# A change to a kernel

A Trainium2 kernel in raw Bass. Each change is traced through the code before it is run; then its result is given, and at the end why.

## The inputs

From the reference program:

~~~python
D_MODEL = 2048
BATCH = 1
SEQ = 256
DEPTH = 1
DEC_BATCH = 8
DEC_SEQ = 8
PAST_LEN = 2048
PAGE_SIZE = 128
LRU_WIDTH = D_MODEL // 2
LRU_BLOCKS = 16
LRU_BLOCK = LRU_WIDTH // LRU_BLOCKS
LRU_C = 8.0
CONV_WIDTH = 4
DN_HEAD_DIM = 128
DN_HEADS = (D_MODEL // 2) // DN_HEAD_DIM
DN_DK = DN_HEAD_DIM
DN_DV = DN_HEAD_DIM
DN_QK = DN_HEADS * DN_DK
DN_VW = DN_HEADS * DN_DV
DN_CHUNK = 64
POOL_WIDTH = D_MODEL // 2
POOL_WINDOWS = (2, 4, 8, 16)
POOL_GROUPS = 4
POOL_GROUP = POOL_WIDTH // POOL_GROUPS
POOL_BUF = 15
D_FF = 4 * D_MODEL
EPS = 1e-6
IN_SPLITS = (LRU_WIDTH, LRU_WIDTH, DN_QK, DN_QK, DN_VW, DN_VW, DN_HEADS, DN_HEADS, POOL_WIDTH, D_MODEL, D_MODEL, D_MODEL)
D_IN = sum(IN_SPLITS)
kernel_name = 'hybrid_rglru_deltanet_pool_step'
~~~

The reference program's inputs, by name, type and shape:

~~~text
x_prompt: float32 [1, 256, 2048]
x_sample: float32 [8, 8, 2048]
state_lru_h: float32 [1, 8, 1024]
state_lru_conv: float32 [1, 8, 3, 1024]
state_dn_s: float32 [1, 8, 8, 128, 128]
state_dn_conv: float32 [1, 8, 3, 3072]
state_pool: float32 [1, 8, 15, 1024]
norm_mix: float32 [1, 2048]
w_in: float32 [1, 2048, 13328]
lru_conv_w: float32 [1, 4, 1024]
lru_conv_b: float32 [1, 1024]
lru_gate_a_w: float32 [1, 16, 64, 64]
lru_gate_a_b: float32 [1, 1024]
lru_gate_x_w: float32 [1, 16, 64, 64]
lru_gate_x_b: float32 [1, 1024]
lru_lambda: float32 [1, 1024]
dn_conv_w: float32 [1, 4, 3072]
dn_a_log: float32 [1, 8]
dn_dt_bias: float32 [1, 8]
dn_norm_w: float32 [1, 128]
pool_w: float32 [1, 4, 256, 256]
pool_scale: float32 [1, 1024]
w_br_lru: float32 [1, 1024, 2048]
w_br_dn: float32 [1, 1024, 2048]
w_br_pool: float32 [1, 1024, 2048]
w_out: float32 [1, 2048, 2048]
norm_mlp: float32 [1, 2048]
w_up: float32 [1, 2048, 8192]
w_down: float32 [1, 8192, 2048]
norm_final: float32 [2048]
~~~

## The kernel

This version passes the check below. Parts that the changes do not touch are left out, as marked.

~~~python
from contextlib import ExitStack
import numpy as np
import concourse.bass as bass
from concourse import mybir
ALU = mybir.AluOpType
ACT = mybir.ActivationFunctionType
F32 = mybir.dt.float32
F32R = mybir.dt.float32r
P = 128
D = 2048
NP, DB, DT = 256, 8, 8
NS = DB * DT
N = NP + NS
W = D // 2
FF = 4 * D
KD, KW = D // P, W // P
# ... lines 17 to 27 left out
C_MIX, C_MLP, C_FIN, C_CW = 0, KD, 2 * KD, 3 * KD
# ... lines 29 to 45 left out
class Chain:
    def __init__(self, eng, sem):
        self.eng, self.sem, self.n, self.loop = eng, sem, 0, None
    def link(self, ins):
        ins.then_inc(self.sem, 1)
        self.n += 1
        if self.loop is None:
            self.eng.wait_ge(self.sem, self.n)
        else:
            it, start, first, per = self.loop
            self.eng.wait_ge(self.sem, it * per + (self.n - first * per))
# ... lines 57 to 63 left out
def cols(t, index, width, lo=0, n=None, rows=P):
# ... lines 65 to 68 left out
def build(nc, A):
    with ExitStack() as ctx:
# ... lines 71 to 77 left out
        LO = nc.alloc_sbuf_tensor_at("lo", [P, RING * TILE], F32R, offset=at_raw)
        XH, XL = sb("x_hi", KD * N, F32R), sb("x_lo", KD * N, F32R)
        OH, OL = sb("o_hi", KW * N, F32R), sb("o_lo", KW * N, F32R)
        MG = sb("merged", KD * N)
        at_qkv = place[0]
        QKV = sb("qkv", 24 * N)
        SCR = sb("scratch", 24 * N)
        at_end = place[0]
        MH = nc.alloc_sbuf_tensor_at("merged_hi", [P, KD * N], F32R, offset=at_qkv + 4 * KD * N)
        ML = nc.alloc_sbuf_tensor_at("merged_lo", [P, KD * N], F32R, offset=at_qkv + 8 * KD * N)
        assert at_qkv + 12 * KD * N == at_end
        X2 = QKV[:, 0:KD * N]
        V0 = 16 * N
        PRM = sb("params", NPAR)
        R = sb("rms_scale", N)
# ... lines 93 to 99 left out
        ident, ones = sb("ident", P), sb("ones", P)
# ... lines 101 to 109 left out
        def scr(lo, n, rows=P):
# ... lines 111 to 116 left out
        SQ8, SQA = MG[:, 0:8 * N], MG[:, 0:2 * N]
        GQ = (G2, G2, G2, MG[:, 14 * N:16 * N])
# ... lines 119 to 144 left out
        T0, T1, T2 = RT[0], RT[1], scr(17 * N, N)
        SQB, TOK = QKV[:, 16 * N:18 * N], scr(18 * N, 5 * 4)
        tokens = ((P, 0), (P, P), (NS, 2 * P))
        MB = [ctx.enter_context(nc.psum_tensor(f"main{i}", [P, 512], F32)) for i in range(4)]
        AX = [ctx.enter_context(nc.psum_tensor(f"aux{i}", [P, 512], F32)) for i in range(4)]
        def sem(name):
            return ctx.enter_context(nc.semaphore(name))
        raw_full = [sem(f"raw_full{i}") for i in range(RING)]
        hi_ready = sem("hi_ready")
        lo_ready, tile_used, evacuated = sem("lo_ready"), sem("tile_used"), sem("evacuated")
        (const_loaded, conv_in_loaded, ones_ready, masks_ready, xhi_ready, xlo_ready, sq_used, var_ready, sqrt_ready) = map(sem, (
            "const_loaded", "conv_in_loaded", "ones_ready", "masks_ready", "xhi_ready", "xlo_ready", "sq_used", "var_ready",
            "sqrt_ready"))
        x_loaded = [sem(f"x_loaded{i}") for i in range(8)]
        sqx_ready, sqx_pool, sqx_sum = sem("x_squares"), sem("x_squares_pool"), sem("x_squares_sum")
        prefix_ready, tail_copied, conv_ready, th_ready, qkv_ready = map(sem, (
            "prefix_ready", "tail_copied", "conv_ready", "th_ready", "qkv_ready"))
        (row_a, row_b, row_c, row_d, row_e, row_f, row_g, row_psum, row_cols, row_beg, qk_sq) = map(sem, (
            "row_abs", "row_exp", "row_one_plus", "row_ln", "row_decay", "row_decay_exp", "row_gamma", "row_psum",
            "row_cols", "row_exp_cols", "qk_sq"))
        (gw_loaded, gates_psum, gate_tanh, la_ready, a_ready, m_ready, root_ready, h_ready, lho_copied,
         gsq_ready, gin_ready, gth_ready) = map(sem, (
            "gw_loaded", "gates_psum", "gate_tanh", "log_a_ready", "a_ready", "one_minus_a2", "root_ready",
            "h_ready", "lho_copied", "gelu_sq", "gelu_in", "gelu_tanh"))
        of_ready, ohi_ready, o_ready = sem("of_ready"), sem("ohi_ready"), sem("o_ready")
        gate_ready, merged_ready, mhi_ready, mlo_ready = map(sem, (
            "gate_ready", "merged_ready", "merged_hi_ready", "merged_lo_ready"))
        (rm_ready, bc_psum, dt_ready, dt_exp, dtm_ready, qg_ready, khat_ready, vt_ready, tok_psum, tok_scaled,
         lt_ready, xt_psum, x_ready, y_psum, y_ready, z_psum, uw_psum, w0_ready, s1_psum, s1_ready, ws_ready,
         w1_psum, w_ready, fin_psum, dn_done, ss_loaded, ss_stored) = map(sem, (
            "dn_rows", "dn_bcast_psum", "dn_decay_in", "dn_decay_exp", "dn_decay_masked", "dn_qg", "dn_khat",
            "dn_v_copied", "dn_tok_psum", "dn_tok_scaled", "dn_lt", "dn_xt_psum", "dn_x", "dn_y_psum", "dn_y",
            "dn_z_psum", "dn_uw_psum", "dn_w0", "dn_s1_psum", "dn_s1", "dn_ws", "dn_w1_psum", "dn_w", "dn_fin_psum",
            "dn_done", "dn_state_loaded", "dn_state_stored"))
        pool_loaded, pfx_ready, ptail_copied, d_ready, py_psum = map(sem, (
            "pool_loaded", "pool_prefix", "pool_tail", "pool_d", "pool_psum"))
        osq_ready, o_ss_psum, ro_ready, zm_ready, zb_psum, zr_tanh = map(sem, (
            "o_sq", "o_ss_psum", "o_scale_rows", "z_rows", "z_bcast", "z_tanh"))
        x2_loaded, sq2_ready, sq2_used, sq2_sum, xh2_ready, xg2_ready = map(sem, (
            "residual_loaded", "sq2_ready", "sq2_used", "sq2_sum", "xh2_ready", "xg2_ready"))
        hf_ready, hm_ready, out_ready = map(sem, ("relu2_hi", "relu2_lo", "out_ready"))
# ... lines 186 to 191 stand in the diff
        @block.sync
        def _(sp):
            def load_x(i):
                sp.dma_start(MG[:, 2 * i * N:2 * (i + 1) * N], A["x"][:, 2 * i * N:2 * (i + 1) * N]) \
                    .then_inc(x_loaded[i], 16)
            def load(n0, per, it, j, w, row, col):
                n = n0 + it * per + j
                slot = n % RING
                if n >= RING:
                    sp.wait_ge(tile_used, n + 1)
                rows = w[row:row + 512] if isinstance(row, int) else w[bass.ds(row, 512)]
                src = rows[:, col:col + 256] if isinstance(col, int) else rows[:, bass.ds(col, 256)]
                sp.dma_start(RAW[:, slot * TILE:(slot + 1) * TILE].rearrange("p (b c) -> p b c", b=4),
                             src.rearrange("(b p) c -> p b c", p=P)).then_inc(raw_full[slot], 16)
            def first(j):
                load(0, 8, 0, j, A["w_in"], j // 2 * 512, Q0 + j % 2 * 256)
            def qkv(it):
                for j in range(8):
                    load(QKV_N, 8, it, j, A["w_in"], j % 4 * 512, it * 512 + (Q0 + j // 4 * 256))
            def lru(it):
                for j in range(8):
                    load(LRU_N, 8, it, j, A["w_in"], j % 4 * 512, it * 256 + (XL0, GL0)[j // 4])
            def gated(it, n0, name):
                for s in range(2):
                    for j in range(4):
                        load(n0, 12, it, 6 * s + j, A["w_in"], j * 512, it * 512 + (G0[name] + s * 256))
                    for j in range(2):
                        load(n0, 12, it, 6 * s + 4 + j, A["w_back"], BACK[name] + j * 512, it * 512 + s * 256)
            load_x(0)
            first(0)
            load_x(1)
            first(1)
            for i in (2, 3):
                load_x(i)
            for j in (2, 3):
                first(j)
            for i in (4, 5, 6, 7):
                load_x(i)
            for j in (4, 5, 6, 7):
                first(j)
            for j in range(2):
                slot = (BA_N + j) % RING
                sp.wait_ge(tile_used, BA_N + j + 1)
                sp.dma_start(RAW[:, slot * TILE:(slot + 1) * TILE].rearrange("p (b c) -> p b c", b=8),
                             A["w_in"][j * 1024:(j + 1) * 1024, BA0:BA0 + P]
                             .rearrange("(b p) c -> p b c", p=P)).then_inc(raw_full[slot], 16)
            for it in range(1, 6):
                qkv(it)
            for it in range(0, 4):
                lru(it)
            for it in range(0, 4):
                gated(it, GPL_N, "lru")
            for j in range(16):
                load(POOL_N, 16, 0, j, A["w_in"], j % 4 * 512, U0 + j // 4 * 256)
            for it in range(0, 4):
                gated(it, GPP_N, "pool")
            for j in range(16):
                load(Z_N, 16, 0, j, A["w_in"], j % 4 * 512, Z0 + j // 4 * 256)
            for it in range(0, 4):
                gated(it, GPD_N, "dn")
            for it in range(0, 4):
                for j in range(8):
                    load(OUT_N, 8, it, j, A["w_back"], j % 4 * 512, it * 512 + j // 4 * 256)
            for it in range(8):
                for j in range(16):
                    load(MLP_N, 32, it, j, A["w_up"], j % 4 * 512, it * 1024 + j // 4 * 256)
# ... lines 258 to 265 stand in the diff
        @block.gpsimd
        def _(pool):
            ch = Chain(pool, pool_step)
            pool.memset(ones[:], 1.0).then_inc(ones_ready, 1)
            def select(t, pattern, base, mult, op=ALU.is_ge, fill=0.0):
                ch.link(pool.affine_select(out=t, in_=t, compare_op=op, fill=fill, base=base,
                                           pattern=pattern, channel_multiplier=mult))
            pool.memset(EONE[:], 0.0)
            pool.memset(PAD[0][:, 0:CW - 1], 0.0)
            pool.memset(PAD[1][:, 0:CW - 1], 0.0)
            pool.memset(ident[:], 0.0)
            pool.memset(MASKI[:], 1.0)
            pool.memset(LM[:], 1.0)
            pool.memset(M1T[:], 1.0)
            pool.memset(BM[:], 1.0)
            pool.memset(RS[:].bitcast(F32), 0.0)
            pool.memset(SELS[:].bitcast(F32), 0.0)
            pool.memset(ID2[:], 0.0)
            pool.memset(SEG, 1.0)
            pool.memset(SMALL[:, 0:2], 1.0)
            for g in range(GROUPS):
                pool.memset(RC[:, 16 * g:16 * (g + 1)], 1.0 / (2 << g))
            ch.link(pool.memset(F16[:], 0.0))
            pool.memset(EONE[:, 15:16], 1.0)
            ch.link(pool.memset(SELS[0:8, 0:P].bitcast(F32), 1.0))
            ch.link(pool.memset(SELS[32:40, 0:P].bitcast(F32), 1.0))
            for g in range(GROUPS):
                for t in range((2 << g) - 1):
                    pool.memset(RC[:, 16 * g + t:16 * g + t + 1], 1.0 / (t + 1))
            pool.memset(SEG[:, 0:NP:P], 0.0)
            pool.memset(SEG[:, NP:N:DT], 0.0)
            pool.memset(SMALL[0:HEADS, 0:1], float(P) ** -0.5)
            select(ident[:], [[-1, P]], 0, 1, ALU.not_equal, 1.0)
            select(SMALL[:, 1:2], [[0, 1]], -HEADS, 1)
            for c in range(2):
                select(MASKI[:, c * P:(c + 1) * P], [[1, P]], 0, -1)
            select(MASKI[:, NP:N], [[1, NS]], 0, -1)
            select(MASKI[:, NP:N], [[-DT, DB], [0, DT]], 0, 1)
            select(MASKI[:, NP:N], [[DT, DB], [0, DT]], DT - 1, -1)
            select(BM[:], [[-DT, DB]], 0, 1)
            select(BM[:], [[DT, DB]], DT - 1, -1)
# ... lines 307 to 336 left out
            for r in (0, 32):
# ... lines 338 to 340 left out
                ins = pool.tensor_tensor(ID2[r:r + 16, :], ident[r:r + 16, r:r + 8], ident[r:r + 16, r + 8:r + 16],
# ... lines 342 to 432 left out
            for g in range(GROUPS):
                if g:
                    pool.wait_ge(d_ready, g)
                    pool.wait_ge(ptail_copied, g)
                for m in range(2):
                    c = 2 * g + m
                    ins = pool.tensor_copy(samples[m][:, :, 0:PB],
                                           PI[:, c * 120:(c + 1) * 120].rearrange("p (b t) -> p b t", b=DB))
                ins.then_inc(pfx_ready, 1)
                pool.wait_ge(pfx_ready, g + 1)
                pool.wait_ge(evacuated, POOL_T + 2 * g + 2 + BANKS)
                for m in range(2):
                    c = 2 * g + m
                    pool.tensor_copy(PO[:, c * 135:c * 135 + PB], ups[:, m, NP:NP + PB])
                    ins = pool.tensor_copy(
                        PO[:, c * 135 + PB:(c + 1) * 135].rearrange("p (b t) -> p b t", b=DB),
                        samples[m][:, :, DT:DT + PB])
                ins.then_inc(ptail_copied, 1)
            pool.wait_ge(ptail_copied, GROUPS)
            pool.dma_start(A["pool_out"], PO).then_inc(out_stored, 16)
            pool.wait_ge(out_stored, 48)
            pool.wait_ge(o_ready, 8)
            rows(4)
            half(4)
            pool.wait_ge(ro_ready, 1)
            for s in range(4):
                if s:
                    pool.wait_ge(zb_psum, s)
                for m in range(2):
                    h = 2 * s + m
                    ins = pool.tensor_scalar(ZRM[m], RS[:, 0:N].bitcast(F32), ID2[:, h:h + 1], None, ALU.mult)
                ins.then_inc(zm_ready, 1)
            pool.wait_ge(o_ready, 12)
            pool.dma_start(X2, A["x"]).then_inc(x2_loaded, 16)
            pool.wait_ge(mlo_ready, 8)
            for n in (*range(1, 8), *range(9, 15)):
                pool.wait_ge(sq2_ready, n)
                if n > 1:
                    pool.wait_ge(sq2_used, n - 1)
                acc = SQA if n < 8 else SQB
                if n in (1, 9):
# ... lines 474 to 479 stand in the diff
            for j in range(tiles):
                split(n0, per, it, j)
                for step in after.get(j + 1, ()):
                    step()
        def walk_ahead(split, n0, per, it, tiles, after):
            split(n0, per, it, 0)
            for j in range(tiles):
                if j + 1 < tiles:
                    split(n0, per, it, j + 1)
                for step in after.get(j + 1, ()):
                    step()
        def lru_steps(step, it):
            return {pos: [lambda k=k: step(it, k) for k in ks]
                    for pos, ks in ((3, (0,)), (4, (1,)), (5, (2, 3)), (6, (4,)), (7, (5, 6, 7)))}
        def qkv_steps(rms, silu, rows):
            steps = {0: [rms], 1: [lambda: silu(0)], 4: [lambda: silu(1)]}
            for s in range(2, 11):
                steps[4 * s - 1] = [lambda s=s: silu(s)]
            for i, part in enumerate((0, 1, 6, 2, 4, 5)):
                steps[10 + 4 * i] = [lambda part=part: rows(part)]
            return steps
        def down_tile(d):
            return 16 + d // 2 * 4 + 2 + d % 2
        def dn_place(k, peeled):
            if peeled:
                after = (0, 6, 11, 14, 17, 21, 24, 28, 30, 33, 35, 38, 40, 43, 45, 48, 51, 54, 59)[k]
                return 5 + after // 8, after % 8
            if k < 6:
                return ((1, 7), (2, 5), (3, 7), (4, 2), (4, 5), (4, 7))[k]
            return (5 + (k - 6) // 2, (3, 7)[k % 2]) if k < 18 else (11, 6)
        def dn_steps(step, h, late):
            steps = {}
            for k in range(19):
                pos = dn_place(k, False)[0] + 4
                if (pos > 12) == late:
                    steps.setdefault(pos - 12 * late, []).append(lambda k=k: step(h, k))
            return steps
        @block.scalar
        def _(act):
            ch = Chain(act, act_step)
            act.dma_start(PRM[:], A["params"]).then_inc(const_loaded, 16)
            act.dma_start(LH0[:], A["lru_h0"]).then_inc(const_loaded, 16)
            def split(n0, per, it, j):
# ... lines 523 to 526 left out
                act.activation(HI[:, slot * TILE:(slot + 1) * TILE], RAW[:, slot * TILE:(slot + 1) * TILE],
                               ACT.Copy).then_inc(hi_ready, 1)
# ... lines 529 to 534 left out
            for g in range(4):
# ... lines 536 to 538 left out
                for k in range(4 * g, 4 * g + 4):
                    if k % 2 == 0:
                        act.wait_ge(x_loaded[k // 2], 16)
                    act.activation(XH[:, k * N:(k + 1) * N], MG[:, k * N:(k + 1) * N], ACT.Copy,
                                   scale=PRM[:, C_MIX + k:C_MIX + k + 1]).then_inc(xhi_ready, 1)
                split(0, 8, 0, 2 * g + 1)
                for i in (2 * g, 2 * g + 1):
                    act.activation(QKV[:, 2 * i * N:2 * (i + 1) * N], MG[:, 2 * i * N:2 * (i + 1) * N],
# ... lines 547 to 550 left out
            def row_scalars(part):
# ... lines 552 to 562 left out
                if part == 3:
                    act.wait_ge(row_cols, 1)
                    for c, n in enumerate((P, P, NS)):
# ... lines 566 to 586 left out
            def qk_squares(i):
                if i == 0:
                    act.wait_ge(qkv_ready, 8)
                    act.wait_ge(xlo_ready, KD)
# ... lines 591 to 595 left out
            def lru_step(it, k):
# ... lines 597 to 618 left out
                elif k == 5:
                    act.wait_ge(of_ready, it + 1)
                    act.activation(cols(OH, it, 2 * N), GL, ACT.Copy).then_inc(ohi_ready, 1)
# ... lines 622 to 632 left out
            def dn_step(h, k):
                if k == 0:
# ... lines 635 to 638 left out
                    act.activation(VT, cols(QKV, h, N, V0), ACT.Copy).then_inc(vt_ready, 1)
                elif k == 1:
                    act.wait_ge(tok_psum, h + 1)
                    for c, n in enumerate((P, P, NS)):
                        act.activation(VB[0:n, c * P:(c + 1) * P], AX[2][0:n, c * P:(c + 1) * P], ACT.Copy,
                                       scale=cols(COL, h, 1, c * 56 + 16, 1, n))
                    for c, n in enumerate((P, P, NS)):
                        act.activation(KBG[0:n, c * P:(c + 1) * P], AX[3][0:n, c * P:(c + 1) * P], ACT.Copy,
                                       scale=cols(COL, h, 1, c * 56 + 48, 1, n))
                    for c, n in enumerate((P, P, NS)):
                        ins = act.activation(KDC[0:n, c * P:(c + 1) * P], AX[3][0:n, c * P:(c + 1) * P], ACT.Copy,
                                             scale=cols(COL, h, 1, c * 56 + 40, 1, n))
                    ins.then_inc(tok_scaled, 1)
                elif k == 15:
                    act.wait_ge(uw_psum, h + 1)
                    act.activation(W0, AX[0][:, 0:P], ACT.Copy)
                    act.activation(U12[:, 0:P], AX[0][:, P:2 * P], ACT.Copy)
                    act.activation(U12[0:NS, P:2 * P], AX[0][0:NS, 2 * P:3 * P], ACT.Copy)
                    act.activation(COMB[:, P:N], AX[1][:, P:N], ACT.Copy, scale=-1.0).then_inc(w0_ready, 1)
                elif k == 16:
                    act.wait_ge(s1_psum, h + 1)
                    act.activation(S1, AX[2][:, 0:P], ACT.Copy).then_inc(s1_ready, 1)
# ... lines 661 to 673 left out
            def pool_hi(g):
                act.wait_ge(of_ready, 4 + g + 1)
                act.activation(OH[:, 2 * g * N:2 * (g + 1) * N], DD, ACT.Copy).then_inc(ohi_ready, 1)
# ... lines 677 to 683 left out
            def z_gate(s):
# ... lines 685 to 687 left out
                act.activation(OH[:, 2 * s * N:2 * (s + 1) * N], O1, ACT.Copy).then_inc(ohi_ready, 1)
            walk(split, Z_N, 16, 0, 16, {**late(3, GPP_T, 4), 4: [o_squares], 6: [lambda: root(3)],
                                         8: [lambda: z_gate(0)], 12: [lambda: z_gate(1)], 16: [lambda: z_gate(2)]})
            def merged_hi(strip):
                act.wait_ge(merged_ready, strip + 1)
                act.activation(cols(MH, strip, 2 * N), cols(MG, strip, 2 * N), ACT.Copy, scale=0.5) \
# ... lines 694 to 702 left out
            def residual(s):
                act.wait_ge(evacuated, s * 2 + (OUT_T + 2 + BANKS))
                if not isinstance(s, int) or s:
                    act.wait_ge(sq2_used, s)
                act.activation(GS[:], cols(X2, s, 2 * N), ACT.Square).then_inc(sq2_ready, 1)
                for m in range(2):
                    ins = act.activation(cols(XH, s, 2 * N, m * N, N), cols(X2, s, 2 * N, m * N, N), ACT.Copy,
                                         scale=cols(PRM, s, 2, C_MLP + m, 1))
                ins.then_inc(xh2_ready, 1)
            def out(it, after):
                walk(split, OUT_N, 8, it, 8, {**after, 8: [lambda: residual(it * 2)]})
            out(0, late_dn(3))
            for it in range(1, 4):
                out(it, {4: [lambda: residual(it * 2 - 1)]})
            def relu2(it, s):
                act.wait_ge(evacuated, it * 24 + (MLP_T + 2 * s + 2 + BANKS))
                if not isinstance(it, int) or it * 4 + s:
                    act.wait_ge(hm_ready, it * 4 + s)
                ch.link(act.activation(HF, GS[:], ACT.Square))
                act.activation(OH[:, 2 * s * N:2 * (s + 1) * N], HF, ACT.Copy).then_inc(hf_ready, 1)
            def mlp(it, after):
                ups_ = {8 + 4 * s: [lambda s=s: relu2(it, s)] for s in range(4)}
                walk(split, MLP_N, 32, it, 32, {**ups_, **after})
            def last_squares(d):
                act.wait_ge(evacuated, 7 * 24 + MLP_T + 8 + 2 * d + 2 + BANKS)
                act.wait_ge(sq2_used, 8 + d)
                act.activation(GS[:], X2[:, 2 * d * N:2 * (d + 1) * N], ACT.Square).then_inc(sq2_ready, 1)
                if d < 6:
                    for c in (2 * d, 2 * d + 1):
                        ins = act.activation(MG[:, c * N:(c + 1) * N], X2[:, c * N:(c + 1) * N], ACT.Copy,
                                             scale=PRM[:, C_FIN + c:C_FIN + c + 1])
                    ins.then_inc(gained, 1)
            mlp(0, {4: [lambda: residual(7)], 6: [lambda: root(4)]})
            for it in range(1, 7):
                mlp(it, {})
            mlp(7, {down_tile(d) + 4: [lambda d=d: last_squares(d)] for d in range(6)})
            last_squares(6)
            act.activation(TOK[:, 16:17], ones[:, 0:1], ACT.Sqrt)
            for m in range(2):
                act.wait_ge(evacuated, 7 * 24 + MLP_T + 8 + 2 * 7 + m + 1 + BANKS)
                if m == 0:
                    act.wait_ge(last_summed, 1)
                act.activation(GS[:, m * N:(m + 1) * N], X2[:, (14 + m) * N:(15 + m) * N], ACT.Square) \
# ... lines 746 to 751 stand in the diff
            link = ch.link
            dve.sem_inc(lo_ready, RING)
            dve.sem_inc(evacuated, BANKS)
            def tt(out, a, b, op):
                return dve.tensor_tensor(out, a, b, op)
            def ts(out, a, s1, op0, s2=None, op1=None):
                return dve.tensor_scalar(out, a, s1, s2, op0, op1) if op1 is not None else \
                    dve.tensor_scalar(out, a, s1, None, op0)
            def stt(out, a, s, b, op0, op1):
                return dve.scalar_tensor_tensor(out=out, in0=a, scalar=s, in1=b, op0=op0, op1=op1)
            def split(n0, per, it, j):
                slot = (n0 + it * per + j) % RING
                dve.wait_ge(hi_ready, it * per + (n0 + j + 1))
                t = slice(slot * TILE, (slot + 1) * TILE)
                tt(LO[:, t], RAW[:, t], HI[:, t].bitcast(F32), ALU.subtract).then_inc(lo_ready, 1)
            def tile_done(n0, per, it, j):
                dve.wait_ge(tile_used, it * per + (n0 + j + 1 + RING))
            def rsqrt(n, ss, t0, t1, t2, out, inv_n, rows_scale=None):
                link(ts(t0, ss, inv_n, ALU.mult, EPS, ALU.add))
                dve.sem_inc(var_ready, 1)
                dve.wait_ge(sqrt_ready, n)
                link(dve.reciprocal(t1, t1))
                link(tt(t2, t1, t1, ALU.mult))
                link(tt(t2, t2, t0, ALU.mult))
                link(ts(t2, t2, -0.5, ALU.mult, 1.5, ALU.add))
                ins = tt(out, t1, t2, ALU.mult)
                if rows_scale is not None:
                    link(ins)
                    ins = ts(out, out, rows_scale, ALU.mult)
                return ins
            dve.wait_ge(const_loaded, 32)
            for lo, hi in ((C_CW, C_CW + 24 * CW), (C_GA, C_GX + KW), (C_DNW, C_DNW + 1)):
                ins = ts(PRM[:, lo:hi], PRM[:, lo:hi], 0.5, ALU.mult)
            link(ins)
            for g in range(4):
                split(0, 8, 0, 2 * g)
                for k in range(4 * g, 4 * g + 4):
                    dve.wait_ge(xhi_ready, k + 1)
                    c = slice(k * N, (k + 1) * N)
                    stt(XL[:, c], MG[:, c], PRM[:, C_MIX + k:C_MIX + k + 1], XH[:, c].bitcast(F32),
# ... lines 792 to 798 left out
            def rms_first():
                dve.wait_ge(sq_used, 1)
                link(rsqrt(1, AX[0][:, 0:N], T0, T1, T2, R[:], 1.0 / D))
            def beta_a():
                dve.wait_ge(masks_ready, 1)
                tile_done(BA_N, 2, 0, 1)
                link(tt(ROW[0], AX[3][0:16, 0:N], R[0:16, :], ALU.mult))
            def scaled(t, dst_prompt, dst_samples):
                b = MB[t % 4]
                tt(dst_prompt, b[:, 0:NP], R[:, 0:NP], ALU.mult)
                tt(dst_samples, b[:, NP:N].rearrange("p (b t) -> p b t", b=DB),
                   R[:, NP:N].rearrange("p (b t) -> p b t", b=DB), ALU.mult).then_inc(evacuated, 1)
# ... lines 811 to 846 left out
            def row_scalars(part):
# ... lines 848 to 867 left out
                elif part == 2:
# ... lines 869 to 876 left out
                    link(tt(sp_[:, NP:N].rearrange("p (b t) -> p b t", b=DB), g3,
                            g3[:, :, DT - 1:DT].to_broadcast([16, DB, DT]), ALU.subtract))
# ... lines 879 to 895 left out
                elif part == 3:
# ... lines 897 to 902 left out
                    for c, n in enumerate((P, P, NS)):
# ... lines 904 to 921 left out
            def lru_step(it, k):
# ... lines 923 to 949 left out
                elif k == 3:
                    tile_done(LRU_N, 8, it, 7)
                    for m in range(2):
                        tt(GL[:, m * N:(m + 1) * N], MB[2 + m][:, 0:N], R[:], ALU.mult).then_inc(evacuated, 1)
# ... lines 954 to 971 left out
            def gate(n0, t0, it, s):
                tile_done(n0, 12, it, 6 * s + 3)
                dve.wait_ge(evacuated, it * 8 + (t0 + 4 * s + BANKS))
                for m in range(2):
                    tt(GS[:, m * N:(m + 1) * N], MB[m][:, 0:N], R[:], ALU.mult).then_inc(evacuated, 1)
            def merge(n0, t0, g0, it, s, branch):
                tile_done(n0, 12, it, 6 * s + 5)
                dve.wait_ge(gate_ready, it * 2 + (g0 + s + 1))
                for m in range(2):
                    dst = GS[:, m * N:(m + 1) * N] if branch else cols(MG, it, 4 * N, (2 * s + m) * N, N)
# ... lines 982 to 986 left out
                sums = cols(MG, it, 4 * N, 2 * s * N, 2 * N)
# ... lines 988 to 997 left out
            def dn_step(h, k):
                if k == 0:
                    dve.wait_ge(bc_psum, h + 1)
                    for c, (n, lo, hi) in enumerate(((P, 0, P), (P, P, 2 * P), (NS, NP, N))):
# ... lines 1002 to 1007 left out
                elif k == 1:
# ... lines 1009 to 1013 left out
                    m = M1T[:, None, :].to_broadcast([P, 2, P])
# ... lines 1015 to 1017 left out
                    idb = ident[:, None, :].to_broadcast([P, 2, P])
                    tt(XT[:, 0:NP].rearrange("p (c i) -> p c i", c=2), idb,
                       YY[:, 0:NP].rearrange("p (c i) -> p c i", c=2), ALU.subtract)
                    tt(XT[0:NS, NP:N], ident[0:NS, 0:NS], YY[0:NS, NP:N], ALU.subtract).then_inc(lt_ready, 1)
# ... lines 1022 to 1027 left out
                elif k < 15 and k % 2:
# ... lines 1029 to 1031 left out
                    ins = tt(YY[:, 0:NP].rearrange("p (c i) -> p c i", c=2),
                             AX[1][:, 0:NP].rearrange("p (c i) -> p c i", c=2),
                             m[:, None, :].to_broadcast([P, 2, P]), ALU.mult)
# ... lines 1035 to 1050 left out
                elif k == 17:
# ... lines 1052 to 1054 left out
                    tt(WX.rearrange("p (b v) -> p b v", b=4), U12[0:NS, None, P:2 * P].to_broadcast([NS, 4, P]),
                       BM[0:NS, 0:4, None].to_broadcast([NS, 4, P]), ALU.mult).then_inc(w_ready, 1)
# ... lines 1057 to 1089 left out
            def pool_sums(g):
# ... lines 1091 to 1107 left out
                link(tt(F16[:].rearrange("p (m c) -> p m c", m=2), src[:, :, PB:PB + 16],
                        RC[:, None, 16 * g:16 * (g + 1)].to_broadcast([P, 2, 16]), ALU.mult))
# ... lines 1110 to 1139 left out
            def z_out(s):
                tile_done(Z_N, 16, 0, 4 * s + 3)
                for m in range(2):
                    tt(GS[:, m * N:(m + 1) * N], MB[2 * (s % 2) + m][:, 0:N], R[:], ALU.mult).then_inc(evacuated, 1)
# ... lines 1144 to 1186 left out
            def rms_mlp():
                dve.wait_ge(sq2_used, 8)
                link(rsqrt(4, AX[0][:, 0:N], T0, T1, T2, R[:], 1.0 / D))
            def relu2(it, s):
                tile_done(MLP_N, 32, it, 4 * s + 3)
                for m in range(2):
                    stt(GS[:, m * N:(m + 1) * N], MB[2 * (s % 2) + m][:, 0:N], 0.0, R[:], ALU.max, ALU.mult) \
                        .then_inc(evacuated, 1)
                dve.wait_ge(hf_ready, it * 4 + (s + 1))
                c = slice(2 * s * N, 2 * (s + 1) * N)
                tt(OL[:, c], HF, OH[:, c].bitcast(F32), ALU.subtract).then_inc(hm_ready, 1)
            def down(it, d):
                tile_done(MLP_N, 32, it, down_tile(d))
                for m in range(2):
                    x = X2[:, (2 * d + m) * N:(2 * d + m + 1) * N]
                    tt(x, MB[2 * (d % 2) + m][:, 0:N], x, ALU.add).then_inc(evacuated, 1)
            def mlp(it, after):
                own = {8 + 4 * s: [lambda s=s: relu2(it, s)] for s in range(4)}
                own.update({down_tile(d) + 4: [lambda d=d: down(it, d)] for d in range(6)})
                walk(split, MLP_N, 32, it, 32, {**own, **after})
            mlp(0, {4: [lambda: residual(3, 1), fold_squares], 6: [rms_mlp]})
            for it in range(1, 8):
                mlp(it, {2: [lambda it=it: down(it - 1, 6)], 3: [lambda it=it: down(it - 1, 7)]})
            down(7, 6)
            dve.wait_ge(last_half, 1)
            tt(X2[:, 14 * N:15 * N], MB[2][:, 0:N], X2[:, 14 * N:15 * N], ALU.add).then_inc(evacuated, 1)
            dve.wait_ge(sq2_used, 14)
            dve.wait_ge(sq2_ready, 15)
            link(tt(SQB, SQB, GS[:], ALU.add))
            tt(SQB[:, 0:N], SQB[:, 0:N], SQB[:, N:2 * N], ALU.add).then_inc(last_summed, 1)
            link(dve.memset(TOK[:, 0:16], 1.0))
            tile_done(MLP_N, 32, 7, 31)
            tt(X2[:, 15 * N:16 * N], MB[3][:, 0:N], X2[:, 15 * N:16 * N], ALU.add).then_inc(evacuated, 1)
            dve.wait_ge(last_sums, 1)
            for c, (n, lo) in enumerate(tokens):
                ins = ts(TOK[0:n, c:c + 1], AX[c][0:n, 0:1], 1.0 / D, ALU.mult, EPS, ALU.add)
            link(ins)
            dve.sem_inc(tok_var, 1)
            v, y, t, r = (TOK[:, 4 * i:4 * i + 3] for i in range(4))
            dve.wait_ge(tok_root, 1)
            link(dve.reciprocal(y, y))
            link(tt(t, y, y, ALU.mult))
            link(tt(t, t, v, ALU.mult))
            link(ts(t, t, -0.5, ALU.mult, 1.5, ALU.add))
# ... lines 1231 to 1237 stand in the diff
                else:
                    ins = stt(MG[:, c], X2[:, c], PRM[:, C_FIN + k:C_FIN + k + 1], AX[3][:, 0:N], ALU.mult, ALU.mult)
                ins.then_inc(out_ready, 1)
        @block.tensor
        def _(pe):
            pe.sem_inc(tile_used, RING)
            def product(bank, hi, lo, xh, xl, first, last):
                pe.matmul(bank, hi, xh, start=first, stop=False)
                pe.matmul(bank, hi, xl, start=False, stop=False)
                return pe.matmul(bank, lo, xh, start=False, stop=last)
            def tile(n0, per, t0, tper, it, j, t, kb, blocks, xh, xl, wait=None, between=(), half=None):
                slot = (n0 + it * per + j) % RING
                pe.wait_ge(lo_ready, it * per + (n0 + j + 1 + RING))
                if wait is not None:
                    pe.wait_ge(*wait)
                for m in range(2):
                    if kb == 0:
                        pe.wait_ge(evacuated, it * tper + (t0 + t + m + 1))
                    for k in range(4):
                        at = slot * TILE + k * 256 + m * P
                        x = slice((kb + k) * N, (kb + k + 1) * N)
                        ins = product(MB[(t + m) % 4][:, 0:N], HI[:, at:at + P], LO[:, at:at + P],
                                      xh[:, x], xl[:, x], kb + k == 0, kb + k == blocks - 1)
                        for b, step in between:
                            if b == 4 * m + k and b < 7:
                                step()
                    if half is not None and m == 0:
                        ins.then_inc(half, 1)
                ins.then_inc(tile_used, 1)
                for b, step in between:
                    if b == 7:
                        step()
            def first_tile(j):
                g, s = j // 2, j % 2
                pe.wait_ge(lo_ready, j + 1 + RING)
                for k in range(4 * g, 4 * g + 4):
                    pe.wait_ge(xlo_ready, k + 1)
                    x = slice(k * N, (k + 1) * N)
                    for m in range(2):
                        at = j % RING * TILE + k % 4 * 256 + m * P
                        ins = product(MB[2 * s + m][:, 0:N], HI[:, at:at + P], LO[:, at:at + P], XH[:, x], XL[:, x],
                                      k == 0, k == KD - 1)
# ... lines 1280 to 1284 left out
            def beta_a(j):
                slot = (BA_N + j) % RING
                pe.wait_ge(lo_ready, BA_N + j + 1 + RING)
                for k in range(8 * j, 8 * j + 8):
                    x = slice(k * N, (k + 1) * N)
                    at = slot * TILE + k % 8 * P
                    ins = product(AX[3][:, 0:N], HI[:, at:at + P], LO[:, at:at + P], XH[:, x], XL[:, x],
                                  k == 0, k == KD - 1)
# ... lines 1293 to 1306 left out
            def turn_rows():
                pe.wait_ge(row_g, 1)
                for c, (n, lo, hi) in enumerate(((P, 0, P), (P, P, 2 * P), (NS, NP, N))):
                    for i, row in enumerate((ROW[9], ROW[2], ROW[8])):
                        ins = pe.transpose(AX[0][0:n, c * 48 + i * 16:c * 48 + (i + 1) * 16], row[:, lo:hi],
                                           ident[0:16, 0:16])
# ... lines 1313 to 1344 left out
            def dn_step(h, k, first):
# ... lines 1346 to 1358 left out
                elif k == 1:
# ... lines 1360 to 1364 left out
                    for c, (n, lo, hi) in enumerate(units):
                        pe.transpose(AX[2][0:n, c * P:(c + 1) * P], VT[:, lo:hi], ident[:])
                        ins = pe.transpose(AX[3][0:n, c * P:(c + 1) * P], KT[:, lo:hi], ident[:])
                    ins.then_inc(tok_psum, 1)
                elif k == 2:
                    pe.wait_ge(lt_ready, h + 1)
                    for n, lo, hi in units[0:2]:
                        pe.transpose(AX[0][:, lo:hi], XT[:, lo:hi], ident[:])
                    mm(AX[0][0:NS, NP:N], XT[:, NP:N], ident[:, 0:NS]).then_inc(xt_psum, 1)
# ... lines 1374 to 1389 left out
                elif k == 15:
                    pe.wait_ge(x_ready, h * 7 + 7)
                    for c, (n, lo, hi) in enumerate(units):
# ... lines 1393 to 1407 left out
                elif k == 17:
# ... lines 1409 to 1411 left out
                    pe.transpose(AX[1][0:NS, 2 * P:3 * P], WS[:, 0:NS], ident[:]).then_inc(w1_psum, 1)
# ... lines 1413 to 1469 left out
                for m in range(2):
                    ins = pe.matmul(AX[m][:, 0:N], SELS[:, 0:P], ZRM[m], start=True, stop=True)
                ins.then_inc(zb_psum, 1)
            for s in range(4):
                strip(Z_N, 16, Z_T, 8, 0, 4 * s, 2 * s, XH, XL,
                      between={1: [(7, o_sums)], 5: [(7, lambda: z_rows(0))], 9: [(7, lambda: z_rows(1))],
                               13: [(7, lambda: z_rows(2))]})
            gated(0, GPD_N, GPD_T, None, 12, 8, {1: [(7, lambda: z_rows(3))]})
            for it in range(1, 4):
                gated(it, GPD_N, GPD_T, None, None, 8)
            def sum_squares():
                pe.wait_ge(sq2_sum, 1)
                pe.matmul(AX[0][:, 0:N], ones[:], SQA[:, 0:N], start=True, stop=True).then_inc(sq2_used, 1)
            def out(it):
                for s in range(2):
                    strip(OUT_N, 8, OUT_T, 4, it, 4 * s, 2 * s, MH, ML,
                          waits=(lambda i: (mlo_ready, 2 * (i + 1))) if isinstance(it, int) and s == 0 else None)
            out(0)
            for it in range(1, 4):
                out(it)
            def mlp(it, between):
                for s in range(4):
                    strip(MLP_N, 32, MLP_T, 24, it, 4 * s, 2 * s, XH, XL, between=between,
                          waits=(lambda i: (xg2_ready, 2 * (i + 1))) if isinstance(it, int) and it + s == 0 else None)
                for j in range(16):
                    d, half = j // 4 * 2 + j % 2, j // 2 % 2
                    tile(MLP_N, 32, MLP_T, 24, it, 16 + j, 8 + 2 * d, 4 * half, 8, OH, OL,
                         (hm_ready, it * 4 + 2 * (half + 1)) if j in (0, 2) else None,
                         half=last_half if it == 7 and j == 15 else None)
            mlp(0, {3: [(7, sum_squares)]})
            for it in range(1, 8):
                mlp(it, {})
            def token_sums(block, first, last):
                for c, (n, lo) in enumerate(tokens):
                    ins = pe.matmul(AX[c][0:n, 0:1], block[:, lo:lo + n], ones[:, 0:1], start=first, stop=last)
                return ins
            pe.wait_ge(last_summed, 1)
            token_sums(SQB[:, 0:N], True, False)
            for m in range(2):
                pe.wait_ge(last_squared, m + 1)
                ins = token_sums(GS[:, m * N:(m + 1) * N], False, m == 1)
            ins.then_inc(last_sums, 1)
            pe.wait_ge(tok_rms, 1)
            for c, (n, lo) in enumerate(tokens):
                ins = pe.matmul(AX[3][:, lo:lo + n], TOK[:, 12 + c:13 + c].to_broadcast([P, P]), ident[:, 0:n],
                                start=True, stop=True)
            ins.then_inc(rms_spread, 1)
LINKS = {"lru": 8, "gpl": 4, "gpp": 6, "rglru": 1}
def kernel(x_prompt, x_sample, state_lru_h, state_lru_conv, state_dn_s, state_dn_conv, state_pool,
           norm_mix, w_in, lru_conv_w, lru_conv_b, lru_gate_a_w, lru_gate_a_b, lru_gate_x_w, lru_gate_x_b,
           lru_lambda, dn_conv_w, dn_a_log, dn_dt_bias, dn_norm_w, pool_w, pool_scale,
           w_br_lru, w_br_dn, w_br_pool, w_out, norm_mlp, w_up, w_down, norm_final):
    import concourse.bacc as bacc
    from concourse.bass_utils import run_bass_kernel_spmd
    a = lambda t: np.asarray(t)
    chan = lambda t: np.ascontiguousarray(t.reshape(t.shape[0], -1, P).transpose(2, 1, 0)).reshape(P, -1)
    vec = lambda t: a(t).reshape(-1, P).T
    head_rows = lambda t: np.pad(a(t).reshape(-1, 1), ((HEADS, P - 2 * HEADS), (0, 0)))
    x = np.concatenate([a(x_prompt).reshape(NP, D), a(x_sample).reshape(NS, D)])
    conv_w = np.concatenate([a(dn_conv_w)[0], a(lru_conv_w)[0]], axis=1)
    conv_in = np.concatenate([a(state_dn_conv)[0], a(state_lru_conv)[0]], axis=2).reshape(DB * (CW - 1), -1)
    params = np.concatenate([vec(norm_mix), vec(norm_mlp), vec(norm_final), chan(conv_w), vec(lru_conv_b),
                             vec(lru_gate_a_b), vec(lru_gate_x_b), vec(lru_lambda), vec(pool_scale),
                             vec(dn_norm_w), head_rows(dn_a_log), head_rows(dn_dt_bias)], axis=1)
    gates = np.zeros((P, KW, 2, P), np.float32)
    for g, t in enumerate((lru_gate_a_w, lru_gate_x_w)):
        t = a(t)[0].reshape(KW, 2, 64, 64)
        for i in range(2):
            gates[64 * i:64 * (i + 1), :, g, 64 * i:64 * (i + 1)] = t[:, i].transpose(1, 0, 2)
    inputs = {
        "x": chan(x), "params": params, "gates": gates.reshape(P, -1), "conv_in": chan(conv_in),
        "lru_h0": chan(a(state_lru_h)[0]), "pool_in": chan(a(state_pool)[0].reshape(DB * PB, W)),
        "pool_w": a(pool_w)[0].reshape(GROUPS, 2, P, GW_).transpose(2, 0, 1, 3).reshape(P, -1),
        "s_in": a(state_dn_s)[0], "w_in": a(w_in)[0],
        "w_back": np.concatenate([a(w_out)[0], a(w_br_lru)[0], a(w_br_dn)[0], a(w_br_pool)[0]]),
        "w_up": a(w_up)[0], "w_down": a(w_down)[0],
    }
    inputs = {k: np.ascontiguousarray(t) for k, t in inputs.items()}
    outputs = {"y": (P, KD * N), "conv_out": (P, CT * 27), "lru_out": (P, KW * (DB + 1)),
               "pool_out": (P, KW * (DB + 1) * PB), "s_out": (DB, HEADS, P, P), "p_out": (HEADS, P, P)}
    nc = bacc.Bacc("TRN2", target_bir_lowering=False, num_devices=1)
    A = {k: nc.dram_tensor("in_" + k, t.shape, F32, kind="ExternalInput").ap() for k, t in inputs.items()}
    A.update({k: nc.dram_tensor("out_" + k, s, F32, kind="ExternalOutput").ap() for k, s in outputs.items()})
    build(nc, A)
    r = run_bass_kernel_spmd(nc, [{"in_" + k: t for k, t in inputs.items()}], core_ids=[0]).results[0]
    rows = lambda k, n: r["out_" + k].reshape(P, -1, n).transpose(2, 1, 0).reshape(n, -1)
    y, conv, lru, pooled = rows("y", N), rows("conv_out", 27), rows("lru_out", 9), rows("pool_out", 135)
    return (y[:NP].reshape(1, NP, D), y[NP:].reshape(DB, DT, D),
            lru[0:1].reshape(1, 1, W), conv[0:3, 3 * W:].reshape(1, 1, 3, W),
            r["out_p_out"].reshape(1, 1, HEADS, P, P), conv[0:3, :3 * W].reshape(1, 1, 3, 3 * W),
# ... lines 1560 to 1563 left out
~~~

## The check

Each version is built for the chip and then run in the instruction-level simulator with its race detector on. The run must end, and the outputs must be finite and agree with the reference within bounds. A version can fail by a data race, a semaphore race, a deadlock, NaN or inf, wrong values, a read of memory that it has not written, or a refusal by the build. The simulator fills memory that was never written with NaN and refuses most reads of bytes that still belong to an earlier tile. The race detector takes semaphore waits and drains, with what follows from them, as order. Queue order serves between TensorE's matmuls and transposes, except in the row-tile case below; on another engine it does not order a compute instruction's write after an earlier compute instruction's read, whatever the distance. It also counts as data races, when nothing orders them, two engines on one PSUM bank and 32-partition quadrant, reads included; two matmuls from different row tiles of one tiling mode into one bank and quadrant; and two Pool instructions in which different Q7 cores both read or both write the same 16 partitions, the cores being counted from each operand's start partition. A wait on an engine's compute instruction covers its earlier compute instructions. Most reads of SBUF or PSUM bytes last written under another tensor's name are refused, padding included.

## Change 1, to the kernel above

~~~diff
--- before.py
+++ after.py
@@ -186,6 +186,7 @@
         (last_half, last_squared, last_summed, last_sums, tok_var, tok_root, tok_rms, rms_spread, gained) = map(sem, (
             "last_half", "last_squared", "last_summed", "last_sums", "token_var", "token_root", "token_rms",
             "rms_spread", "gained"))
+        rms_copied, pool_scaled = sem("rms_copied"), sem("pool_scaled")
         out_stored, y_stored = sem("out_stored"), sem("y_stored")
         dve_step, act_step, pool_step = sem("dve_step"), sem("act_step"), sem("pool_step")
         block = ctx.enter_context(nc.Block())
@@ -258,8 +259,11 @@
                 for j in range(16):
                     d = j // 4 * 2 + j % 2
                     load(MLP_N, 32, it, 16 + j, A["w_down"], it * 1024 + j // 2 % 2 * 512, d * 256)
-            for i in range(8):
-                sp.wait_ge(out_ready, 2 * (i + 1))
+            for i in (0, 1, 2, 4, 3, 6, 7, 5):
+                if i in (4, 5):
+                    sp.wait_ge(pool_scaled, i - 3)
+                else:
+                    sp.wait_ge(out_ready, 2 * (i + 1) if i < 4 else 2 * (i - 1))
                 sp.dma_start(A["y"][:, 2 * i * N:2 * (i + 1) * N], MG[:, 2 * i * N:2 * (i + 1) * N]) \
                     .then_inc(y_stored, 16)
             sp.wait_ge(y_stored, 128)
@@ -474,6 +478,12 @@
                     pool.tensor_copy(acc, GS[:]).then_inc(sq2_used, 1)
                 else:
                     pool.tensor_tensor(acc, acc, GS[:], ALU.add).then_inc(sq2_used, 1)
+            pool.wait_ge(gained, 6)
+            pool.wait_ge(rms_copied, 1)
+            for k in (8, 10):
+                pair = MG[:, k * N:(k + 2) * N].rearrange("p (m c) -> p m c", m=2)
+                pool.tensor_tensor(pair, pair, R[:, None, :].to_broadcast([P, 2, N]), ALU.mult) \
+                    .then_inc(pool_scaled, 1)
         def joined(a, b):
             return {i: [*a.get(i, ()), *b.get(i, ())] for i in {*a, *b}}
         def walk(split, n0, per, it, tiles, after):
@@ -746,6 +756,8 @@
                     .then_inc(last_squared, 1)
             act.wait_ge(tok_var, 1)
             act.activation(TOK[:, 4:7], TOK[:, 0:3], ACT.Sqrt).then_inc(tok_root, 1)
+            act.wait_ge(rms_spread, 1)
+            act.activation(R[:], AX[3][:, 0:N], ACT.Copy).then_inc(rms_copied, 1)
         @block.vector
         def _(dve):
             ch = Chain(dve, dve_step)
@@ -1231,7 +1243,7 @@
             tt(r, y, t, ALU.mult).then_inc(tok_rms, 1)
             dve.wait_ge(rms_spread, 1)
             dve.wait_ge(gained, 6)
-            for k in range(KD):
+            for k in (*range(8), *range(12, KD)):
                 c = slice(k * N, (k + 1) * N)
                 if k < 12:
                     ins = tt(MG[:, c], MG[:, c], AX[3][:, 0:N], ALU.mult)
~~~

### Trace

1. The diff, hunk by hunk.
   - Two semaphores are added, `rms_copied` and `pool_scaled`.
   - SP's store loop runs over `i` in 0, 1, 2, 4, 3, 6, 7, 5. It waits on `pool_scaled` for 4 and 5, and on `out_ready` for the others, with new counts.
   - Pool gains waits on `gained` 6 and `rms_copied` 1. It then makes two in-place multiplies on `MG` blocks 8-9 and 10-11 by `R`, each adding one to `pool_scaled`.
   - ScalarE gains a wait on `rms_spread` 1 and a copy of `AX[3][:, 0:N]` into `R`, which adds one to `rms_copied`.
   - VectorE's final loop skips `k` = 8 to 11.

2. SP counts. VectorE's order is now k = 0..7, 12..15, each with `ins.then_inc(out_ready, 1)`, twelve increments in all.
   - i = 0 waits for 2 (k = 0, 1), i = 1 for 4, i = 2 for 6 and i = 3 for 8 (k = 6, 7).
   - i = 6 waits for 2·5 = 10, which is k = 12, 13. i = 7 waits for 12, which is k = 14, 15.
   - i = 4 waits for `pool_scaled` 4 − 3 = 1, the k = 8 pair. i = 5 waits for 2, the k = 10 pair.
   - Eight stores of 16 give `y_stored` 128, the count SP already waits for.

   Every store follows the writes of its blocks, and no wait asks for a count that is never reached.

3. Can the new waits form a cycle?
   - `rms_spread` comes from PE after `pe.wait_ge(tok_rms, 1)`. VectorE raises `tok_rms` after `tok_root`, which ScalarE raises just before its new wait.
   - `rms_copied` then releases Pool, and Pool releases SP.
   - VectorE's final loop waits on `rms_spread` and `gained` only, and neither depends on Pool or SP.
   - `gained` reaches 6 from `last_squares(d)` for d = 0..5. Those calls need `sq2_used` up to 8 + 5 = 13. Pool's loop supplies that before Pool reaches its new waits, since the loop runs to n = 14.

   The chain is acyclic.

4. Pool's data. For k = 8, `MG[:, 8 * N:10 * N]` viewed as `p m c` has shape [P, 2, N], and `R[:, None, :].to_broadcast([P, 2, N])` has the same shape.
   - Both operands are in SBUF, which suits GpSimd; PSUM would be out of its reach, and the copy into `R` serves that need.
   - Who writes those `MG` bytes last? `last_squares(4)` covers c = 8, 9 and `last_squares(5)` covers c = 10, 11. Each ends with `ins.then_inc(gained, 1)`, and Pool waits for 6, so both are complete.
   - VectorE's loop no longer touches blocks 8 to 11.
   - Each Pool instruction takes all 128 partitions from partition 0, and the two instructions use disjoint `MG` columns, so no core meets another core's bytes.

5. Does ScalarE overwrite `R` while someone still reads it? The last readers of `R` in the printed tail are VectorE's `relu2` calls, `stt(GS..., R[:], ALU.max, ALU.mult)`.
   - Those precede `tt(r, y, t, ALU.mult).then_inc(tok_rms, 1)` on VectorE, and a wait covers the engine's earlier instructions.
   - PE waits for `tok_rms`, then raises `rms_spread`, and ScalarE waits for that.

   So the write of `R` is ordered after those reads, and Pool's read is ordered after the write by `rms_copied`. All 320 columns of `R` are written.

6. The source of that copy. PE writes `AX[3][:, lo:lo + n]` for `tokens` = (128, 0), (128, 128), (64, 256), which covers columns 0 to 319. `ins.then_inc(rms_spread, 1)` sits on the last matmul. PE's matmuls complete in program order, so ScalarE reads finished data written under `AX[3]`, and no PE write into the bank is still open.

7. Who else uses `AX[3]` at that time? VectorE's loop begins after
   `dve.wait_ge(rms_spread, 1)`
   `dve.wait_ge(gained, 6)`
   and each trip reads `AX[3][:, 0:N]` over all 128 partitions. That holds for `tt(MG[:, c], MG[:, c], AX[3][:, 0:N], ALU.mult)` at k = 0..7 and for the `stt` form at k = 12..15.

   ScalarE's `act.activation(R[:], AX[3][:, 0:N], ACT.Copy)` reads the same bank and all four quadrants after the same `rms_spread` 1. Is one of them held behind the other?
   - VectorE's two waits: `rms_spread` comes from PE, before either reader starts. The six `gained` increments come from ScalarE's `last_squares`, well before its copy, so they cover nothing after themselves.
   - ScalarE's wait: only `rms_spread`. Nothing VectorE does at k = 0 or later releases it.
   - `rms_copied` is awaited by Pool alone. `out_ready` and `pool_scaled` are awaited by SP alone.

   No edge runs either way between the ScalarE read and any of VectorE's twelve reads.

8. Does it matter that both are reads? The Trainium skill's page on PSUM says two different engines on one bank and quadrant at the same time raise `PSUM_COLLISION`, a ScalarE read against a VectorE read included. It adds that the hardware does not arbitrate and that colliding readers mostly get wrong data. The check counts the same pair as a data race, reads included. One semaphore value, `rms_spread` 1, releases both engines. By then `gained` is already 6, since ScalarE finished `last_squares(5)` before its `TOK` square root. The first VectorE trip and the ScalarE copy therefore start together.

9. The remaining places. VectorE writes `MG` blocks 0..7 and 12..15, and Pool writes 8..11, so they are disjoint. Pool and VectorE share no PSUM. `rms_copied` and `pool_scaled` each have one incrementing engine and rise in order, so no semaphore race appears. SBUF use does not grow.

10. Forecast. The counts, the bytes in `MG` and `R`, and the absence of a cycle all hold. The fault is the unordered pair on the `AX[3]` bank: ScalarE's copy into `R` against VectorE's final multiplies. It is present on every schedule because no semaphore separates the two, and it is met as soon as `rms_spread` rises, ahead of any comparison of outputs. The race detector should report a PSUM bank conflict.

Verdict before the run: it fails with a data race (chance of passing: 4 in 100).

### Result

The version failed with a data race.

~~~text
PsumBankConflict: PSUM bank conflict (core 0): DVE READ(aux3) and the earlier Activation READ(aux3) both use PSUM bank 7, partitions 0-31, and nothing orders them: the earlier instruction is Activation instruction #953 and engine DVE is only synchronized with Activation instructions through #952.
Prior Instruction I-4043 : ACT Activation wait:S[rms_spread]>=1 out=[dt.float32@rms_scale_62_set:[[320, 128], [1, 320]]] in=[dt.float32@aux3_set:[[512, 128], [1, 320]], 0, 1, 0] func=ActivationFunctionType.Copy  update:S[rms_copied]++1
Current Instruction I-7379 : DVE TensorTensor wait:S[gained]>=6 out=[dt.float32@merged_56_set:[[5120, 128], [1, 320]]] in=[dt.float32@merged_56_set:[[5120, 128], [1, 320]], dt.float32@aux3_set:[[512, 128], [1, 320]]] op=AluOpType.mult  update:S[out_ready]++1
~~~

## Trying a fix

Step 7 found this fault. Activation #953 is ScalarE's copy of `AX[3]` into `R`; VectorE's first final multiply, the printed DVE TensorTensor, is synchronized only through #952. VectorE must also wait for `rms_copied`, which ends that read.

~~~diff
--- before.py
+++ after.py
@@ -1243,4 +1243,5 @@
             tt(r, y, t, ALU.mult).then_inc(tok_rms, 1)
             dve.wait_ge(rms_spread, 1)
+            dve.wait_ge(rms_copied, 1)
             dve.wait_ge(gained, 6)
             for k in (*range(8), *range(12, KD)):
~~~

The count `rms_copied` 1 comes with the end of ScalarE's copy, so all twelve VectorE reads of `AX[3]` follow it. The copy needs only `rms_spread`, whose chain ends in VectorE work before this wait, so no cycle arises. The value rises once and both waiters ask for 1. The remaining risk is a second fault hidden behind the first, such as an earlier reader of `R` in a left-out line; the printed order makes that unlikely. Chance of passing: 91 in 100.

The patched version passed the check.

The run confirms in the simulator that the added wait clears the conflict with no deadlock or second fault; it was not run on a chip. The patch cures the fault, giving up only the overlap of ScalarE's copy with VectorE's final loop. "VectorE must also wait for `rms_copied`" is too strong: any order between the readers, or separate banks, would serve.

## Why change 1 failed

The rule is in the message, the stated check and the Trainium skill's PSUM page: two engines on one bank and quadrant must be ordered, reads included. In the kernel before the change, only VectorE read `AX[3]` after `rms_spread`.

A chip would be harmed if the reads overlap: that page reports `PSUM_COLLISION` for ScalarE-read against VectorE-read, and mostly wrong data for the readers. No run on a chip is shown.

The trace in hindsight. The forecast was right, and by the real cause. Step 7 decided it by listing both engines' waits and finding no edge between the copy and VectorE's reads; step 8 supplied the rule that reads count.

Step 3 is false in two places. Of `rms_spread` and `gained` it says "neither depends on Pool or SP". Both depend on Pool's additions to `sq2_used` and on SP's tile loads, but on nothing that Pool or SP does after a new wait. Of `sq2_used` 13 it says "Pool's loop supplies that". Pool supplies 12 (n = 1 to 7 and 9 to 13); PE's `sum_squares` supplies the eighth. The finding that no cycle exists still stands.

The patched version passed with the store counts, Pool multiplies, ScalarE's copy and skipped `k` range unchanged, which bears out the conclusions of steps 2 to 5 in the simulator. It has one edge more than step 3 examined, VectorE's wait for `rms_copied`, and still ran to the end.

To carry over. When a change gives a second engine a read of a PSUM bank and quadrant that another engine already reads, look for waits that order the two readers; two reads by different engines need that order too, unless they use separate banks or quadrants.
